# Expert item loop and row-store semaphores: fewer waits per trip, and the blank fill of spare expert rows counted on the row-store semaphores

A Trainium2 kernel in raw Bass, reviewed for correctness before it was run.

## The reference

~~~python
import jax, jax.numpy as jnp
from jax import lax
import numpy as np
D_MODEL = 1024
BATCH = 1
SEQ = 256
DEPTH = 1
DEC_BATCH = 8
DEC_SEQ = 16
PAST_LEN = 512
CHUNK = 64
D_CONV_A = D_MODEL
D_CONV_B = D_MODEL
K_A = 3
K_B = 31
N_GROUPS = 4
EXPERTS_PER_GROUP = 8
N_EXPERTS = N_GROUPS * EXPERTS_PER_GROUP
TOP_K_IN_GROUP = 2
D_EXPERT = D_MODEL // 2
RMS_EPS = 1e-6
LN_EPS = 1e-5
SPLITS = (D_CONV_A, 2 * D_CONV_A, 3 * D_CONV_A, 3 * D_CONV_A + D_CONV_B, 3 * D_CONV_A + 2 * D_CONV_B)
IN_COLS = 3 * D_CONV_A + 2 * D_CONV_B + 2 * D_MODEL
kernel_name = "hybrid_shortconv_conformer_hmoe_stream_step"
def rms_norm(x, g):
    x32 = x.astype(jnp.float32)
    y = x32 * lax.rsqrt(jnp.mean(x32 * x32, axis=-1, keepdims=True) + RMS_EPS)
    return y.astype(x.dtype) * g
def layer_norm(x, g, b):
    x32 = x.astype(jnp.float32)
    mu = jnp.mean(x32, axis=-1, keepdims=True)
    xc = x32 - mu
    var = jnp.mean(xc * xc, axis=-1, keepdims=True)
    return (xc * lax.rsqrt(var + LN_EPS)).astype(x.dtype) * g + b
def causal_depthwise_conv(u, buf, w):
    k = w.shape[0]
    full = jnp.concatenate([buf.astype(u.dtype), u], axis=1)
    y = lax.conv_general_dilated(full, w[:, None, :].astype(u.dtype), window_strides=(1,), padding='VALID',
                                 dimension_numbers=('NWC', 'WIO', 'NWC'), feature_group_count=u.shape[-1])
    return y, full[:, full.shape[1] - (k - 1):, :]
def mixer_block(x, buf_a, buf_b, norm1_g, w_in, gate_b, conv_a_w, w_out_a,
                conv_b_w, conv_b_b, ln_b_g, ln_b_b, w_out_b, b_out_b, w_o):
    xn = rms_norm(x, norm1_g)
    proj = jnp.einsum('btd,dc->btc', xn, w_in)
    b_a, c_a, h_a, glu_a, glu_b, g_in = jnp.split(proj, SPLITS, axis=-1)
    conv_a, new_a = causal_depthwise_conv(c_a * h_a, buf_a, conv_a_w)
    y_a = jnp.einsum('btc,cd->btd', b_a * conv_a, w_out_a)
    u_b = glu_a * jax.nn.sigmoid(glu_b)
    conv_b, new_b = causal_depthwise_conv(u_b, buf_b, conv_b_w)
    v_b = jax.nn.silu(layer_norm(conv_b + conv_b_b, ln_b_g, ln_b_b))
    y_b = jnp.einsum('btc,cd->btd', v_b, w_out_b) + b_out_b
    g_a, g_b = jnp.split(jax.nn.sigmoid(g_in + gate_b), 2, axis=-1)
    out = jnp.einsum('btd,de->bte', g_a * y_a + g_b * y_b, w_o)
    return x + out, new_a, new_b
def hier_moe(x, norm2_g, rg_w, rg_b, re_w, re_b, w_gate, w_up, w_down):
    bsz, t, d = x.shape
    xn = rms_norm(x, norm2_g).reshape(bsz * t, d)
    lg = jnp.einsum('nd,dg->ng', xn, rg_w).astype(jnp.float32) + rg_b.astype(jnp.float32)
    p_group = jax.nn.softmax(lg, axis=-1)
    p_top, grp = lax.top_k(p_group, 1)
    le = (jnp.einsum('nd,de->ne', xn, re_w).astype(jnp.float32) + re_b.astype(jnp.float32))
    le = le.reshape(-1, N_GROUPS, EXPERTS_PER_GROUP)
    le_sel = jnp.take_along_axis(le, grp[:, :, None], axis=1)[:, 0]
    top_l, top_i = lax.top_k(le_sel, TOP_K_IN_GROUP)
    w_top = jax.nn.softmax(top_l, axis=-1) * p_top
    expert_id = grp * EXPERTS_PER_GROUP + top_i
    combine = jnp.sum(jax.nn.one_hot(expert_id, N_EXPERTS, dtype=jnp.float32) * w_top[..., None], axis=1)
    combine = combine.astype(x.dtype)
    out = jnp.zeros_like(xn)
    for e in range(N_EXPERTS):
        hdn = jax.nn.silu(xn @ w_gate[e]) * (xn @ w_up[e])
        out = out + combine[:, e:e + 1] * (hdn @ w_down[e])
    return x + out.reshape(bsz, t, d)
def trunk(x, bufs_a, bufs_b, norm1_g, w_in, gate_b, conv_a_w, w_out_a, conv_b_w, conv_b_b,
          ln_b_g, ln_b_b, w_out_b, b_out_b, w_o, norm2_g, router_group_w, router_group_b,
          router_expert_w, router_expert_b, exp_w_gate, exp_w_up, exp_w_down, final_norm_g):
    new_a, new_b = [], []
    for l in range(DEPTH):
        x, na, nb = mixer_block(x, bufs_a[l], bufs_b[l], norm1_g[l], w_in[l], gate_b[l], conv_a_w[l],
                                w_out_a[l], conv_b_w[l], conv_b_b[l], ln_b_g[l], ln_b_b[l],
                                w_out_b[l], b_out_b[l], w_o[l])
        x = hier_moe(x, norm2_g[l], router_group_w[l], router_group_b[l], router_expert_w[l],
                     router_expert_b[l], exp_w_gate[l], exp_w_up[l], exp_w_down[l])
        new_a.append(na)
        new_b.append(nb)
    return rms_norm(x, final_norm_g), jnp.stack(new_a), jnp.stack(new_b)
def setup_inputs(seed: int = 0) -> dict:
    key = jax.random.key(seed)
    ks = jax.random.split(key, 32)
    f32 = jnp.float32
    nrm = lambda k, shape, s: jax.random.normal(k, shape, f32) * s
    L = DEPTH
    return {
        "x_prompt": nrm(ks[0], (BATCH, SEQ, D_MODEL), 1.0),
        "x_sample": nrm(ks[1], (DEC_BATCH, DEC_SEQ, D_MODEL), 1.0),
        "cache_conv_a": nrm(ks[2], (L, DEC_BATCH, K_A - 1, D_CONV_A), 1.0),
        "cache_conv_b": nrm(ks[3], (L, DEC_BATCH, K_B - 1, D_CONV_B), 1.0),
        "norm1_g": 1.0 + nrm(ks[4], (L, D_MODEL), 0.02),
        "w_in": nrm(ks[5], (L, D_MODEL, IN_COLS), D_MODEL ** -0.5),
        "gate_b": nrm(ks[6], (L, 2 * D_MODEL), 0.02),
        "conv_a_w": nrm(ks[7], (L, K_A, D_CONV_A), K_A ** -0.5),
        "w_out_a": nrm(ks[8], (L, D_CONV_A, D_MODEL), D_CONV_A ** -0.5),
        "conv_b_w": nrm(ks[9], (L, K_B, D_CONV_B), K_B ** -0.5),
        "conv_b_b": nrm(ks[10], (L, D_CONV_B), 0.02),
        "ln_b_g": 1.0 + nrm(ks[11], (L, D_CONV_B), 0.02),
        "ln_b_b": nrm(ks[12], (L, D_CONV_B), 0.02),
        "w_out_b": nrm(ks[13], (L, D_CONV_B, D_MODEL), D_CONV_B ** -0.5),
        "b_out_b": nrm(ks[14], (L, D_MODEL), 0.02),
        "w_o": nrm(ks[15], (L, D_MODEL, D_MODEL), D_MODEL ** -0.5),
        "norm2_g": 1.0 + nrm(ks[16], (L, D_MODEL), 0.02),
        "router_group_w": nrm(ks[17], (L, D_MODEL, N_GROUPS), D_MODEL ** -0.5),
        "router_group_b": nrm(ks[18], (L, N_GROUPS), 0.01),
        "router_expert_w": nrm(ks[19], (L, D_MODEL, N_EXPERTS), D_MODEL ** -0.5),
        "router_expert_b": nrm(ks[20], (L, N_EXPERTS), 0.01),
        "exp_w_gate": nrm(ks[21], (L, N_EXPERTS, D_MODEL, D_EXPERT), D_MODEL ** -0.5),
        "exp_w_up": nrm(ks[22], (L, N_EXPERTS, D_MODEL, D_EXPERT), D_MODEL ** -0.5),
        "exp_w_down": nrm(ks[23], (L, N_EXPERTS, D_EXPERT, D_MODEL), D_EXPERT ** -0.5),
        "final_norm_g": 1.0 + nrm(ks[24], (D_MODEL,), 0.02),
    }
def reference(x_prompt, x_sample, cache_conv_a, cache_conv_b, norm1_g, w_in, gate_b, conv_a_w, w_out_a,
              conv_b_w, conv_b_b, ln_b_g, ln_b_b, w_out_b, b_out_b, w_o, norm2_g, router_group_w,
              router_group_b, router_expert_w, router_expert_b, exp_w_gate, exp_w_up, exp_w_down,
              final_norm_g):
    weights = (norm1_g, w_in, gate_b, conv_a_w, w_out_a, conv_b_w, conv_b_b, ln_b_g, ln_b_b, w_out_b,
               b_out_b, w_o, norm2_g, router_group_w, router_group_b, router_expert_w, router_expert_b,
               exp_w_gate, exp_w_up, exp_w_down, final_norm_g)
    bsz = x_prompt.shape[0]
    zeros_a = jnp.zeros((DEPTH, bsz, K_A - 1, D_CONV_A), x_prompt.dtype)
    zeros_b = jnp.zeros((DEPTH, bsz, K_B - 1, D_CONV_B), x_prompt.dtype)
    y_prompt, new_a_prompt, new_b_prompt = trunk(x_prompt, zeros_a, zeros_b, *weights)
    y_sample, new_a_sample, new_b_sample = trunk(x_sample, cache_conv_a, cache_conv_b, *weights)
    return (y_prompt, y_sample, new_a_prompt, new_a_sample, new_b_prompt, new_b_sample)
_drawn_inputs = setup_inputs
def setup_inputs(seed=0):
    import zlib
    import numpy as np
    out = dict(_drawn_inputs(seed))
    spreads = {}
    factors = {'gate_b': 4.36,
     'ln_b_g': 10.735,
     'ln_b_b': 4.188,
     'b_out_b': 3.543,
     'router_group_b': 14.795,
     'router_expert_b': 11.376,
     'final_norm_g': 8.146,
     'norm2_g': 2.94}
    for name, (base, spread) in spreads.items():
        noise = np.random.default_rng([zlib.crc32(name.encode()), seed]).standard_normal(out[name].shape)
        drawn = base * np.exp(spread * noise) if base else spread * noise
        out[name] = __import__('jax').numpy.asarray(drawn.astype(out[name].dtype))
    for name, factor in factors.items():
        out[name] = (out[name] * factor).astype(out[name].dtype)
    return out
~~~

## The kernel before

This version passed the check below.

Parts that the change does not touch are left out, as marked.

~~~python
from contextlib import ExitStack
import concourse.bass as bass
from concourse import mybir
F32 = mybir.dt.float32
I32 = mybir.dt.int32
U32 = mybir.dt.uint32
BF16 = mybir.dt.bfloat16
ALU = mybir.AluOpType
ACT = mybir.ActivationFunctionType
AX = mybir.AxisListType
P = 128
def trunk_program(nc, x_prompt, x_sample, cache_a, cache_b, norm1_g, w_in, gate_b, conv_a_w, w_out_a, conv_b_w,
                  conv_b_b, ln_b_g, ln_b_b, w_out_b, b_out_b, w_o, norm2_g, group_w, group_b, expert_w, expert_b,
                  w_gate, w_up, w_down, final_g, y_prompt, y_sample, new_a_prompt, new_a_sample, new_b_prompt,
                  new_b_sample):
    D = x_prompt.shape[2]
    NP = x_prompt.shape[1]
    NS, TS = x_sample.shape[0], x_sample.shape[1]
    N = NP + NS * TS
    NT = N // P
    KB = D // P
    KA_TAPS, KB_TAPS = conv_a_w.shape[1], conv_b_w.shape[1]
    HA, HB = KA_TAPS - 1, KB_TAPS - 1
    NE, DE = w_gate.shape[1], w_gate.shape[3]
    NG = group_w.shape[2]
    EPG = NE // NG
    HK = DE // P
    T = 64
    HALF = 512
    RING = 6
    MAX_ITEMS = NE + 2 * N // T
    R = NG + NE
    BIG = 1.0e30
    PA = HA + NP
    SA = HA + TS
    PB, SB = HB + NP, HB + TS
    WA, WB = PA + NS * SA, PB + NS * SB
    SECTION = {"B": 0, "C": 1, "H": 2, "GA": 3, "GB": 4, "gA": 5, "gB": 6}
    CHUNKS = [("GB", 0), ("GA", 0), ("GB", 1), ("GA", 1), ("C", 0), ("H", 0), ("C", 1), ("H", 1), ("B", 0),
              ("B", 1), ("Wa", 0), ("Wa", 1), ("gA", 0), ("gA", 1), ("gB", 0), ("gB", 1), ("Wb", 0), ("Wb", 1),
              ("Wo", 0), ("Wo", 1)]
    NCH = len(CHUNKS)
    GROUPS = []
    for q, (s, half) in enumerate(CHUNKS):
        for j in range(NT if s == "Wo" else HALF // P):
            GROUPS.append((s, j if s == "Wo" else half * (HALF // P) + j, q))
    BY_ACT = ("GB", "C", "Wa", "gA", "gB")
    CHUNK_END = [1 + max(i for i, x in enumerate(GROUPS) if x[2] == q) for q in range(NCH)]
    NBANK = 4
    def group(s, m):
        return [i for i, x in enumerate(GROUPS) if x[0] == s and x[1] == m][0]
    AUX = [("vec", 0, "dve")]
# ... lines 53 to 55 left out
    OUT_TILES = ["ap", "as", "bp", "bs0", "bs1"]
# ... lines 57 to 63 left out
    V_CBB = V_CB + KB_TAPS
    V_LNG, V_LNB, V_BO = V_CBB + 1, V_CBB + 2, V_CBB + 3
    NV = V_BO + 1
    y_rows = nc.dram_tensor("expert_rows", (MAX_ITEMS * T, D), F32, kind="Internal").ap()
    with ExitStack() as ctx:
        def sb(name, shape, dt=F32):
            return ctx.enter_context(nc.sbuf_tensor(name, shape, dt))
        def sem(name):
            return ctx.enter_context(nc.semaphore(name))
        bank = [ctx.enter_context(nc.psum_tensor(f"bank{i}", [P, 512], F32)) for i in range(8)]
        ring = [sb(f"ring{i}", [P, 4096]) for i in range(RING)]
        x_tok = sb("x_tok", [P, NT, D])
        n_tok = sb("n_tok", [P, NT, D])
        merged = n_tok[:, :, :].rearrange("p t d -> p (t d)").rearrange("p (k n) -> p k n", n=N)
        tails = n_tok[:, :, :].rearrange("p t d -> p (t d)")[:, 0:KB * NS * (HA + HB)].rearrange(
            "p (k n) -> p k n", k=KB)
        xT = sb("xT", [P, KB, N])
# ... lines 81 to 83 left out
        cva = sb("cva", [P, KB, N])
        tmp = sb("tmp", [P, HALF // P, N])
        stage = sb("stage", [P, 2, D])
        vec = sb("vec", [P, KB, NV])
# ... lines 88 to 117 left out
        hidT = cvb[:, 7, 0:HK * T].rearrange("p (k t) -> p k t", k=HK)
        y_half = stage[:, 0, 0:HALF]
        rowsA = xT[:, :, :].rearrange("p k n -> p (k n)").rearrange("p (i d) -> p i d", d=D)
        rowsB = cva[:, :, :].rearrange("p k n -> p (k n)").rearrange("p (i d) -> p i d", d=D)
# ... lines 122 to 141 left out
        dve_grp = sem("dve_grp")
        aux_done = sem("aux_done")
        act_aux = sem("act_aux")
        dve_aux = sem("dve_aux")
        conv_b_ops = sem("conv_b_ops")
        conv_a_ops = sem("conv_a_ops")
        dve_chain = sem("dve_chain")
        centred = sem("centred")
        squared = sem("squared")
        scaled = sem("scaled")
        v_ready = sem("v_ready")
        gate_a_merged = sem("gate_a_merged")
        gate_b_merged = sem("gate_b_merged")
        stage_out = [sem(f"stage_out{i}") for i in range(2)]
        tails_ready = sem("tails_ready")
        masks_ready = sem("masks_ready")
        exp_in = sem("exp_in")
        exp_out = sem("exp_out")
        counts_ready = sem("counts_ready")
        tables_ready = sem("tables_ready")
        picked = sem("picked")
        pick_half = sem("pick_half")
        rem_ready = sem("rem_ready")
        gathered = sem("gathered")
        xe_ready = sem("xe_ready")
        gate_up_done = sem("gate_up_done")
        hid_turned = sem("hid_turned")
        hidT_ready = sem("hidT_ready")
        part_ready = [sem(f"part{i}_ready") for i in range(3)]
        rest_ready = sem("rest_ready")
        blank_ready = sem("blank_ready")
        blank_zero = sem("blank_zero")
        sig_ready = sem("sig_ready")
        hid_ready = sem("hid_ready")
        down_done = sem("down_done")
        y_ready = sem("y_ready")
        y_stored = [sem(f"y_stored{i}") for i in range(2)]
        slots_ready = sem("slots_ready")
        all_stored = sem("all_stored")
        rows_in = [sem(f"rows_in{i}") for i in range(2 * NT)]
        final_ready = sem("final_ready")
        y_out = sem("y_out")
        def wait_group_read(eng, g):
            by_act = GROUPS[g][0] in BY_ACT
            n = sum((x[0] in BY_ACT) == by_act for x in GROUPS[:g + 1])
            eng.wait_ge(act_grp if by_act else dve_grp, n)
        def wait_aux_read(eng, a):
            n = sum(x[2] == AUX[a][2] for x in AUX[:a + 1])
            eng.wait_ge(act_aux if AUX[a][2] == "act" else dve_aux, n)
        def slot_fill(q):
            return q % RING, 16 * (q // RING + 1)
        w_in_k = w_in.rearrange("l (k p) c -> p (l k) c", p=P)
        w_sq = {"Wa": w_out_a.rearrange("l (k p) c -> p (l k) c", p=P),
                "Wb": w_out_b.rearrange("l (k p) c -> p (l k) c", p=P),
                "Wo": w_o.rearrange("l (k p) c -> p (l k) c", p=P)}
        w_gu = {0: w_gate.rearrange("l e (k p) c -> (l e) p k c", p=P), 1: w_up.rearrange("l e (k p) c -> (l e) p k c", p=P)}
        w_dn = w_down.rearrange("l e (k p) c -> (l e) p k c", p=P)
        def wide(slot):
            return ring[slot][:, :].rearrange("p (k c) -> p k c", k=KB)
        def deep(slot):
            return ring[slot][:, :].rearrange("p (k c) -> p k c", k=HK)
# ... lines 203 to 224 left out
        OUT_ROWS = [HA, NS * HA, HB, NS // 2 * HB, NS // 2 * HB]
        nbs = new_b_sample.rearrange("l s h d -> (l s h) d")
        OUT_DST = [new_a_prompt.rearrange("l b h d -> (l b h) d"), new_a_sample.rearrange("l s h d -> (l s h) d"),
                   new_b_prompt.rearrange("l b h d -> (l b h) d"), nbs[0:NS // 2 * HB, :], nbs[NS // 2 * HB:, :]]
        ACT_AUX_NEW = sum(x[2] == "act" for x in AUX[:aux("mean")])
        WO_LAST = [[i for i, x in enumerate(GROUPS) if x == ("Wo", t, NCH - 1)][0] for t in range(NT)]
        XE = bank[0][:, 0:KB * T]
        G, U = bank[1][0:T, :], bank[1][T:2 * T, :]
        HT = bank[2][:, 0:HK * T]
        Y = bank[3]
        block = ctx.enter_context(nc.Block())
        @block.sync
        def _(sp):
# ... lines 238 to 240 left out
            for q, (s, half) in enumerate(CHUNKS):
                if q >= RING:
                    sp.wait_ge(grp_done, CHUNK_END[q - RING])
                src = w_sq[s][:, :, half * HALF:(half + 1) * HALF] if s in w_sq else \
                    w_in_k[:, :, SECTION[s] * D + half * HALF:SECTION[s] * D + (half + 1) * HALF]
                sp.dma_start(wide(q % RING), src).then_inc(weights_in[q % RING], 16)
            def expert_weights(e, par, first):
# ... lines 248 to 254 left out
                    sp.dma_start(dst, src[e, :, :, :] if first else
                                 src[bass.ds(e, 1), :, :, :].rearrange("e p k c -> p (e k) c"))\
                      .then_inc(weights_in[q % RING], 16)
            expert_weights(0, 0, True)
            expert_weights(1, 1, True)
            sp.wait_ge(tables_ready, 1)
            with sp.Fori(1, NE // 2) as pair:
                for par in range(2):
                    last_item = sp.value_load(table[0:1, bass.ds(pair * 2 + (NE + par - 1), 1)], min_val=1, max_val=MAX_ITEMS)
                    expert_weights(pair * 2 + par, par, False)
        @block.gpsimd
        def _(pool):
            pool.memset(ident[:], 0.0).then_inc(consts, 1)
            pool.memset(ones[:], 1.0).then_inc(consts, 1)
            pool.wait_ge(consts, 2)
            pool.affine_select(out=ident[:], in_=ident[:], pattern=[[1, P]], compare_op=ALU.not_equal, fill=1.0,
                               base=0, channel_multiplier=-1).then_inc(consts, 1)
            pool.affine_select(out=before[:], in_=ones[:], pattern=[[1, P]], compare_op=ALU.is_gt, fill=0.0,
                               base=0, channel_multiplier=-1).then_inc(consts, 1)
            pool.iota(iota[:], pattern=[[1, T]], base=0, channel_multiplier=0,
                      allow_small_or_imprecise_dtypes=True).then_inc(consts, 1)
            pool.iota(down_rank, pattern=[[-1, NE]], base=NE, channel_multiplier=0,
                      allow_small_or_imprecise_dtypes=True).then_inc(consts, 1)
            pool.memset(ua_k[:, :, 0:HA], 0.0).then_inc(hist_zero, 1)
            pool.memset(ub_k[:, :, 0:HB], 0.0).then_inc(hist_zero, 1)
            for a in (aux("xT", KB - 2), aux("xT", KB - 1)):
                wait_aux_read(pool, a)
            pool.memset(n_tok[:, NT - 1, :], 0.0).then_inc(blank_zero, 1)
            wait_group_read(pool, group("GA", KB - 1))
            pool.wait_ge(blank_zero, 1)
            pool.dma_start(y_rows[NE * T:MAX_ITEMS * T, :].rearrange("(a p) d -> p a d", p=P),
                           n_tok[:, NT - 1, :].unsqueeze(1).to_broadcast([P, (MAX_ITEMS - NE) * T // P, D]))\
                .then_inc(blank_ready, 16)
            wait_group_read(pool, group("H", KB - 1))
            for m in range(KB):
                for src, first, last_col, h in ((ua_k[:, m, PA:WA], 0, SA, HA), (ub_k[:, m, PB:WB], NS * HA, SB, HB)):
                    pool.tensor_copy(tails[:, m, first:first + NS * h].rearrange("p (s n) -> p s n", s=NS),
                                     src.rearrange("p (s n) -> p s n", s=NS)[:, :, last_col - h:last_col])\
                        .then_inc(tails_ready, 1)
            for m in range(KB):
                wait_group_read(pool, group("Wa", m))
                wait_group_read(pool, group("gA", m))
                pool.tensor_tensor(merged[:, m, :], merged[:, m, :], tmp[:, m % 4, :], ALU.mult)\
                    .then_inc(gate_a_merged, 1)
            for m in range(KB):
                pool.wait_ge(gate_a_merged, m + 1)
                wait_group_read(pool, group("Wb", m))
                pool.tensor_tensor(merged[:, m, :], merged[:, m, :], cva[:, m, :], ALU.add).then_inc(gate_b_merged, 1)
            for i in range(NT):
                pool.wait_ge(part_ready[0], i + 1)
                pool.tensor_tensor(n_tok[:, i, :], n_tok[:, i, :], parts[0][:, i, :], ALU.subtract)\
                    .then_inc(rest_ready, 1)
            for i in range(NT):
                pool.wait_ge(part_ready[1], i + 1)
                pool.tensor_tensor(parts[2][:, i, :], n_tok[:, i, :], parts[1][:, i, :], ALU.subtract)\
                    .then_inc(part_ready[2], 1)
            pool.wait_ge(tables_ready, 1)
            pool.wait_ge(blank_ready, 16)
            items = pool.value_load(table[0:1, 2 * NE:2 * NE + 1], min_val=NE, max_val=MAX_ITEMS)
            with pool.Fori(0, items) as i:
                pool.wait_ge(y_ready, i + 1)
                for h in range(2):
                    pool.dma_start(y_rows[bass.ds(i * T, T), h * HALF:(h + 1) * HALF], y_half[h * T:(h + 1) * T, :])\
                        .then_inc(y_stored[h], 16)
            pool.wait_ge(slots_ready, 1)
            pool.wait_ge(all_stored, 1)
            for i in range(NT):
                for c in range(2):
                    pool.indirect_dma_start(
                        out=(rowsA if c == 0 else rowsB)[:, i, :], out_offset=None, in_=y_rows,
                        in_offset=bass.IndirectOffsetOnAxis(ap=slot_u32[c][:, i:i + 1], axis=0))\
                        .then_inc(rows_in[2 * i + c], 16)
        @block.scalar
        def _(act):
            rows = [(V_N1, norm1_g), (V_GATE, gate_b.rearrange("l (a d) -> (l a) d", d=D)),
                    (V_CA, conv_a_w.rearrange("l k d -> (l k) d")), (V_CB, conv_b_w.rearrange("l k d -> (l k) d")),
                    (V_CBB, conv_b_b), (V_LNG, ln_b_g), (V_LNB, ln_b_b), (V_BO, b_out_b)]
            for r, src in rows:
                act.dma_start(stage[r:r + src.shape[0], 0, :], src).then_inc(vec_in, 16)
            act.wait_ge(x_in, 32)
            for i in range(NT):
                act.activation(cva[:, :, :].rearrange("p k n -> p (k n)")[:, i * D:(i + 1) * D], x_tok[:, i, :],
                               ACT.Square, accum_out=small[:, i:i + 1]).then_inc(ssq_ready, 1)
            act.wait_ge(root_in, 1)
            act.activation(small[:, 8:8 + NT], small[:, 4:4 + NT], ACT.Sqrt).then_inc(root_out, 1)
            def read_aux(a):
                name, j, eng = AUX[a]
                if eng != "act":
# ... lines 343 to 365 left out
                       .then_inc(act_aux, 1)
                    if half == 1:
                        wait_aux_read(act, a)
                        act.dma_start(OUT_DST[t], stage[0:n, t % 2, :]).then_inc(stage_out[t % 2], 16)
                elif name == "x2T":
                    act.activation(xT[:, j, :], b[:, 0:N], ACT.Copy).then_inc(act_aux, 1)
            for a in range(aux("ca")):
                read_aux(a)
            act.wait_ge(weights_in[1], 16)
            act.dma_start(stage[0:NS * HA, 1, :], cache_a.rearrange("l s h d -> (l s h) d")).then_inc(cache_in, 16)
            act.dma_start(cvb[0:NS // 2 * HB, :, :].rearrange("p k n -> p (k n)")[:, 0:2 * D].rearrange(
                "p (t d) -> p t d", t=2), cache_b.rearrange("l (t s) h d -> (l s h) t d", t=2))\
                .then_inc(cache_in, 16)
            for g, (s, m, q) in enumerate(GROUPS):
                if g == group("GB", 4):
                    for a in range(aux("ca"), aux("new", 0)):
                        read_aux(a)
                if s in BY_ACT:
                    act.wait_ge(grp_done, g + 1)
                    b = bank[g % NBANK][:, 0:N]
                    if s == "GB":
                        if m >= 4:
                            wait_group_read(act, group("GA", m - 4))
                        act.activation(tmp[:, m % 4, :], b, ACT.Sigmoid).then_inc(act_grp, 1)
                    elif s == "C":
                        wait_group_read(act, group("GA", m + 4) if m < 4 else group("H", m - 4))
                        act.activation(tmp[:, m % 4, :], b, ACT.Copy).then_inc(act_grp, 1)
                    elif s == "Wa":
                        if m == 0:
                            act.wait_ge(aux_done, aux("mean"))
                            act.wait_ge(blank_ready, 16)
                        act.activation(merged[:, m, :], b, ACT.Copy).then_inc(act_grp, 1)
                    elif s == "gA":
                        if m < 4:
                            wait_group_read(act, group("H", m + 4))
                        else:
                            act.wait_ge(gate_a_merged, m - 3)
                        act.activation(tmp[:, m % 4, :], b, ACT.Sigmoid, bias=vec[:, m, V_GATE:V_GATE + 1])\
                           .then_inc(act_grp, 1)
                    else:
                        act.activation(cva[:, m, :], b, ACT.Sigmoid, bias=vec[:, m, V_GATE + 1:V_GATE + 2])\
                           .then_inc(act_grp, 1)
                if g == group("B", 3):
                    for a in range(aux("new", 0), aux("mean")):
                        read_aux(a)
                if g == group("gB", 3):
                    for k in range(KB):
                        act.wait_ge(centred, k + 1)
                        act.activation(sq[:, k, :], cvb[:, k, :], ACT.Square).then_inc(squared, 1)
            act.wait_ge(conv_b_ops, 2 * KB * KB_TAPS)
            act.wait_ge(act_aux, ACT_AUX_NEW)
            act.dma_start(g2, norm2_g.to_broadcast([P, D])).then_inc(g_in, 16)
            act.dma_start(gf, final_g.rearrange("(a d) -> a d", a=1).to_broadcast([P, D])).then_inc(g_in, 16)
            act.dma_start(rw[:, :, 0:NG], group_w.rearrange("l (k p) g -> p (l k) g", p=P)).then_inc(rw_in, 16)
            act.dma_start(rw[:, :, NG:R], expert_w.rearrange("l (k p) g -> p (l k) g", p=P)).then_inc(rw_in, 16)
            act.dma_start(rbias[:, 0:NG], group_b.to_broadcast([P, NG])).then_inc(rw_in, 16)
            act.dma_start(rbias[:, NG:R], expert_b.to_broadcast([P, NE])).then_inc(rw_in, 16)
            act.wait_ge(root_in, 2)
            act.activation(sq[:, 0, :], sq[:, 1, :], ACT.Sqrt).then_inc(root_out, 1)
            for k in range(KB):
                act.wait_ge(scaled, k + 1)
                act.activation(cvb[:, k, :], cvb[:, k, :], ACT.Silu, scale=vec[:, k, V_LNG:V_LNG + 1],
                               bias=vec[:, k, V_LNB:V_LNB + 1]).then_inc(v_ready, 1)
            for i in range(NT):
                wait_group_read(act, WO_LAST[i])
                if i:
                    act.wait_ge(ssq_ready, NT + i)
                act.activation(junk, x_tok[:, i, :], ACT.Square, accum_out=small[:, i:i + 1]).then_inc(ssq_ready, 1)
            act.wait_ge(root_in, 3)
            act.activation(small[:, 8:8 + NT], small[:, 4:4 + NT], ACT.Sqrt).then_inc(root_out, 1)
            for a in range(aux("x2T", 0), aux("logit")):
                read_aux(a)
            for i in range(NT):
                act.wait_ge(aux_done, aux("x2T", KB - 1) + 1)
                act.activation(parts[0][:, i, :], n_tok[:, i, :], ACT.Copy).then_inc(part_ready[0], 1)
            act.wait_ge(exp_in, 1)
            act.activation(gexp, gexp, ACT.Exp).then_inc(exp_out, 1)
            act.activation(dexp, dexp, ACT.Exp).then_inc(exp_out, 1)
            for i in range(NT):
                act.wait_ge(rest_ready, i + 1)
                act.activation(parts[1][:, i, :], n_tok[:, i, :], ACT.Copy).then_inc(part_ready[1], 1)
            act.wait_ge(tables_ready, 1)
            items = act.value_load(table[0:1, 2 * NE:2 * NE + 1], min_val=NE, max_val=MAX_ITEMS)
            xe_f = xe.rearrange("p k t -> p (k t)")
            act.wait_ge(gathered, 1)
            act.activation(xe_f, XE, ACT.Copy).then_inc(xe_ready, 1)
            with act.Fori(0, items) as i:
                act.wait_ge(gate_up_done, i + 1)
                act.wait_ge(hid_ready, i)
                act.activation(sig, G, ACT.Silu).then_inc(sig_ready, 1)
                act.wait_ge(hid_turned, i + 1)
                act.activation(hidT.rearrange("p k t -> p (k t)"), HT, ACT.Copy).then_inc(hidT_ready, 1)
                act.wait_ge(gathered, i + 2)
                act.activation(xe_f, XE, ACT.Copy).then_inc(xe_ready, 1)
            for i in range(NT):
                act.wait_ge(final_ready, i + 1)
                if i:
                    act.wait_ge(ssq_ready, 2 * NT + i)
                act.activation(junk, x_tok[:, i, :], ACT.Square, accum_out=small[:, 16 + i:17 + i]).then_inc(ssq_ready, 1)
            act.wait_ge(root_in, 4)
            act.activation(small[:, 24:24 + NT], small[:, 20:20 + NT], ACT.Sqrt).then_inc(root_out, 1)
            for i in range(NT):
                act.wait_ge(normed, 2 * NT + i + 1)
                dst = y_prompt[0, i * P:(i + 1) * P, :] if i < NP // P else y_sample.rearrange("s t d -> (s t) d")
                act.dma_start(dst, n_tok[:, i, :]).then_inc(y_out, 16)
            act.wait_ge(y_out, 16 * NT)
            act.wait_ge(stage_out[0], 48)
            act.wait_ge(stage_out[1], 32)
        @block.vector
        def _(dve):
            chain = [0]
            def link(ins):
                chain[0] += 1
                ins.then_inc(dve_chain, 1)
                dve.wait_ge(dve_chain, chain[0])
            def rms_scale(n_ssq, n_root, src, mid, root, inv):
                dve.wait_ge(ssq_ready, n_ssq)
                dve.tensor_scalar(mid, src, 1.0 / D, 1e-6, ALU.mult, ALU.add).then_inc(root_in, 1)
                dve.wait_ge(root_out, n_root)
                link(dve.reciprocal(inv, root))
            rms_scale(NT, 1, small[:, 0:NT], small[:, 4:4 + NT], small[:, 8:8 + NT], small[:, 12:12 + NT])
            for i in range(NT):
                dve.tensor_scalar(n_tok[:, i, :], x_tok[:, i, :], small[:, 12 + i:13 + i], None, ALU.mult)\
                   .then_inc(normed, 1)
            def read_aux(a):
# ... lines 491 to 600 left out
            for i in range(NT):
                dve.scalar_tensor_tensor(n_tok[:, i, :], x_tok[:, i, :], small[:, 12 + i:13 + i], g2,
                                         ALU.mult, ALU.mult).then_inc(normed, 1)
            for a in range(aux("x2T", 0), aux("logit")):
# ... lines 605 to 608 left out
            link(dve.tensor_tensor(lg, bank[4 + a % 4][:, 0:NT * R].rearrange("p (i r) -> p i r", i=NT),
                                   rbias.unsqueeze(1).to_broadcast([P, NT, R]), ALU.add))
            dve.tensor_copy(small[:, 42:43], small[:, 12:13]).then_inc(dve_aux, 1)
            def spread(col, n):
                return col.unsqueeze(2).to_broadcast([P, NT, n])
            def first_max(values, n, best, hot_out, ta):
                link(dve.tensor_reduce(best, values, AX.X, ALU.max))
                link(dve.tensor_tensor(ta, values, spread(best, n), ALU.is_equal))
                link(dve.tensor_tensor(ta, ta, down_rank[:, 0:n].unsqueeze(1).to_broadcast([P, NT, n]), ALU.mult))
                link(dve.tensor_reduce(psum_g, ta, AX.X, ALU.max))
                link(dve.tensor_tensor(hot_out, ta, spread(psum_g, n), ALU.is_equal))
# ... lines 620 to 624 left out
            for i in range(NT):
                gh = ghot[:, i, :].unsqueeze(2).to_broadcast([P, NG, EPG])
                gp = gpen[:, i, :].unsqueeze(2).to_broadcast([P, NG, EPG])
                lei = le[:, i, :].rearrange("p (g e) -> p g e", g=NG)
                link(dve.tensor_tensor(lei, lg[:, i, NG:R].rearrange("p (g e) -> p g e", g=NG), gh, ALU.mult))
# ... lines 630 to 656 left out
            dve.tensor_copy(table[:], b[0:1, 0:2 * NE + 1]).then_inc(tables_ready, 1)
            link(dve.tensor_tensor(t0, t0, base_slot.unsqueeze(1).to_broadcast([P, NT, NE]), ALU.add))
            for c in range(2):
                link(dve.tensor_tensor(t1, t0, hot[c], ALU.mult))
                link(dve.tensor_reduce(slot_f[c], t1, AX.X, ALU.add))
                link(dve.tensor_copy(slot_rem[:, c, :], slot_f[c]))
                link(dve.tensor_copy(slot_u32[c], slot_f[c]))
            dve.tensor_copy(small[:, 44:45], small[:, 12:13]).then_inc(slots_ready, 1)
            def pick_tokens():
                for i in range(NT):
                    dve.tensor_scalar(pick[:, i, :], iota[:, :], slot_rem[:, 0, i:i + 1], None, ALU.is_equal)\
                       .then_inc(pick_half, 1)
                for i in range(NT):
                    dve.wait_ge(pick_half, pick_base + i + 1)
                    last = dve.scalar_tensor_tensor(pick[:, i, :], iota[:, :], slot_rem[:, 1, i:i + 1],
                                                    pick[:, i, :], ALU.is_equal, ALU.add)
                last.then_inc(picked, 1)
                dve.wait_ge(picked, pick_n + 1)
                dve.tensor_scalar(slot_rem, slot_rem, -float(T), None, ALU.add).then_inc(rem_ready, 1)
                dve.wait_ge(rem_ready, pick_n + 1)
            dve.wait_ge(tables_ready, 1)
            dve.wait_ge(stage_out[0], 48)
            items = dve.value_load(table[0:1, 2 * NE:2 * NE + 1], min_val=NE, max_val=MAX_ITEMS)
            pick_base, pick_n = 0, 0
            pick_tokens()
            dve.wait_ge(gathered, 1)
            pick_base, pick_n = NT, 1
            pick_tokens()
            with dve.Fori(0, items) as i:
                dve.wait_ge(sig_ready, i + 1)
                dve.wait_ge(hid_turned, i)
                dve.tensor_tensor(hid, U, sig, ALU.mult).then_inc(hid_ready, 1)
                dve.wait_ge(gathered, i + 2)
                pick_base, pick_n = NT * i + 2 * NT, i + 2
                pick_tokens()
                dve.wait_ge(down_done, i + 1)
                for h in range(2):
                    dve.wait_ge(y_stored[h], 16 * i)
                dve.tensor_copy(y_half, Y[:, :]).then_inc(y_ready, 1)
            for h in range(2):
                dve.wait_ge(y_stored[h], 16 * items)
            dve.tensor_copy(small[:, 45:46], small[:, 12:13]).then_inc(all_stored, 1)
            for i in range(NT):
                for c in range(2):
                    dve.wait_ge(rows_in[2 * i + c], 16)
                    rows = (rowsA if c == 0 else rowsB)[:, i, :]
                    ins = dve.scalar_tensor_tensor(x_tok[:, i, :], rows, coef[c][:, i:i + 1], x_tok[:, i, :],
                                                   ALU.mult, ALU.add)
                    if c == 0:
                        link(ins)
                    else:
                        ins.then_inc(final_ready, 1)
            rms_scale(3 * NT, 4, small[:, 16:16 + NT], small[:, 20:20 + NT], small[:, 24:24 + NT], small[:, 28:28 + NT])
            for i in range(NT):
                dve.scalar_tensor_tensor(n_tok[:, i, :], x_tok[:, i, :], small[:, 28 + i:29 + i], gf,
                                         ALU.mult, ALU.mult).then_inc(normed, 1)
        @block.tensor
        def _(pe):
            def start_aux(a):
                if a >= 4:
                    wait_aux_read(pe, a - 4)
                return bank[4 + a % 4]
            def end_aux(ins):
                ins.then_inc(aux_done, 1)
            pe.wait_ge(consts, 6)
            pe.wait_ge(vec_in, 16 * 8)
            b = start_aux(aux("vec"))
            for m in range(KB):
                last = pe.transpose(b[:, m * NV:(m + 1) * NV], stage[0:NV, 0, m * P:(m + 1) * P], ident[0:NV, 0:NV])
            end_aux(last)
            for k in range(KB):
                b = start_aux(aux("xT", k))
                for i in range(NT):
                    pe.wait_ge(normed, i + 1)
                    last = pe.transpose(b[:, i * P:(i + 1) * P], n_tok[:, i, k * P:(k + 1) * P], ident[:, :])
                end_aux(last)
            def cached_rows():
# ... lines 734 to 803 left out
            for k in range(KB):
                b = start_aux(aux("x2T", k))
                for i in range(NT):
                    pe.wait_ge(normed, NT + i + 1)
                    last = pe.transpose(b[:, i * P:(i + 1) * P], n_tok[:, i, k * P:(k + 1) * P], ident[:, :])
                end_aux(last)
            for a in (aux("x2T", KB - 1), aux("x2T", KB - 2)):
# ... lines 811 to 819 left out
            b = start_aux(aux("pos"))
            for i in range(NT):
                for j in range(i + 1):
                    pe.matmul(b[:, i * NE:(i + 1) * NE], before[:, :] if j == i else ones[:, :], both_hot[:, j, :],
                              start=(j == 0), stop=(j == i))
            for j in range(NT):
                last = pe.matmul(b[0:NE, NT * NE:NT * NE + 1], both_hot[:, j, :], ones[:, 0:1],
                                 start=(j == 0), stop=(j == NT - 1))
            end_aux(last)
            pe.wait_ge(counts_ready, 1)
            b = start_aux(aux("table"))
            pe.matmul(b[0:1, 0:NE], ntile, ident[0:NE, 0:NE], start=True, stop=True)
            pe.matmul(b[0:1, NE:2 * NE], ntile, before[0:NE, 0:NE], start=True, stop=True)
            pe.matmul(b[0:1, 2 * NE:2 * NE + 1], ntile, ones[0:NE, 0:1], start=True, stop=True)
            end_aux(pe.matmul(b[:, 2 * NE + 1:3 * NE + 1], ntile_b, before[0:NE, 0:NE], start=True, stop=True))
            def gather(blocks):
                for k in blocks:
                    for c in range(3):
                        for i in range(NT):
                            last = pe.matmul(XE[:, k * T:(k + 1) * T], parts[c][:, i, k * P:(k + 1) * P],
                                             pick[:, i, :], start=(c == 0 and i == 0), stop=(c == 2 and i == NT - 1))
                if KB - 1 in blocks:
                    last.then_inc(gathered, 1)
            pe.wait_ge(picked, 1)
            for part in part_ready:
                pe.wait_ge(part, NT)
            wait_group_read(pe, len(GROUPS) - 1)
            gather(range(KB))
            def item(i, slots, filled):
                pe.wait_ge(xe_ready, i + 1)
                pe.wait_ge(hid_ready, i)
                pe.wait_ge(weights_in[slots[0]], filled[0])
                pe.wait_ge(weights_in[slots[1]], filled[1])
                for k in range(KB):
                    for dst, slot in ((G, slots[0]), (U, slots[1])):
                        last = pe.matmul(dst, xe[:, k, :], wide(slot)[:, k, :], start=(k == 0), stop=(k == KB - 1))
                last.then_inc(gate_up_done, 1)
                pe.wait_ge(picked, i + 2)
                gather(range(KB // 2 - 1))
                pe.wait_ge(hid_ready, i + 1)
                gather([KB // 2 - 1])
                for k in range(HK):
                    last = pe.transpose(HT[:, k * T:(k + 1) * T], hid[:, k * P:(k + 1) * P], ident[0:T, 0:T])
                last.then_inc(hid_turned, 1)
                gather(range(KB // 2, KB))
                pe.wait_ge(hidT_ready, i + 1)
                pe.wait_ge(y_ready, i)
                pe.wait_ge(weights_in[slots[2]], filled[2])
                for k in range(HK):
                    for h in range(2):
                        last = pe.matmul(Y[h * T:(h + 1) * T, :], hidT[:, k, :],
                                         deep(slots[2])[:, k, h * HALF:(h + 1) * HALF],
                                         start=(k == 0), stop=(k == HK - 1))
                last.then_inc(down_done, 1)
            pe.wait_ge(tables_ready, 1)
            with pe.Fori(0, NE // 2) as pair:
                for par in range(2):
                    e = pair * 2 + par
                    n = pe.value_load(table[0:1, bass.ds(e, 1)], min_val=1, max_val=N // T)
                    first = pe.value_load(table[0:1, bass.ds(e + NE, 1)], min_val=0, max_val=MAX_ITEMS - 1)
                    qs = [NCH + 3 * par + c for c in range(3)]
                    slots = [q % RING for q in qs]
                    filled = [pair * 16 + 16 * (q // RING + 1) for q in qs]
                    with pe.Fori(0, n) as j:
                        item(first + j, slots, filled)
_INS = ["x_prompt", "x_sample", "cache_conv_a", "cache_conv_b", "norm1_g", "w_in", "gate_b", "conv_a_w", "w_out_a",
        "conv_b_w", "conv_b_b", "ln_b_g", "ln_b_b", "w_out_b", "b_out_b", "w_o", "norm2_g", "router_group_w",
        "router_group_b", "router_expert_w", "router_expert_b", "exp_w_gate", "exp_w_up", "exp_w_down",
        "final_norm_g"]
def kernel(**inputs):
    import numpy as np
    import concourse.bacc as bacc
    from concourse.bass_utils import run_bass_kernel_spmd
    nc = bacc.Bacc("TRN2", target_bir_lowering=False, num_devices=1)
    arrays, args = {}, []
    for name in _INS:
        a = np.ascontiguousarray(inputs[name])
        arrays[f"in_{name}"] = a
        args.append(nc.dram_tensor(f"in_{name}", a.shape, mybir.dt.from_np(a.dtype), kind="ExternalInput").ap())
    xp, xs, ca, cb = (inputs[n].shape for n in _INS[:4])
    outs = [xp, xs, (ca[0], xp[0]) + tuple(ca[2:]), ca, (cb[0], xp[0]) + tuple(cb[2:]), cb]
    for i, shape in enumerate(outs):
        args.append(nc.dram_tensor(f"out_{i}", tuple(shape), F32, kind="ExternalOutput").ap())
# ... lines 903 to 906 left out
~~~

## The change

The change trims the synchronisation of the expert loop. It drops four per-trip waits that other waits of the same trip or the trip before already imply: two on `hid_ready`, one on `hid_turned` and one on `y_ready`. It also retires the `blank_ready` semaphore. The zero fill of the spare rows of `y_rows` becomes two half-width DMAs that raise `y_stored[0]` and `y_stored[1]`, and later thresholds on those semaphores move up by 16.

~~~diff
--- before.py
+++ after.py
@@ -168,9 +168,8 @@
         hid_turned = sem("hid_turned")
         hidT_ready = sem("hidT_ready")
         part_ready = [sem(f"part{i}_ready") for i in range(3)]
         rest_ready = sem("rest_ready")
-        blank_ready = sem("blank_ready")
         blank_zero = sem("blank_zero")
         sig_ready = sem("sig_ready")
         hid_ready = sem("hid_ready")
         down_done = sem("down_done")
@@ -281,11 +280,13 @@
                 wait_aux_read(pool, a)
             pool.memset(n_tok[:, NT - 1, :], 0.0).then_inc(blank_zero, 1)
             wait_group_read(pool, group("GA", KB - 1))
             pool.wait_ge(blank_zero, 1)
-            pool.dma_start(y_rows[NE * T:MAX_ITEMS * T, :].rearrange("(a p) d -> p a d", p=P),
-                           n_tok[:, NT - 1, :].unsqueeze(1).to_broadcast([P, (MAX_ITEMS - NE) * T // P, D]))\
-                .then_inc(blank_ready, 16)
+            for h in range(2):
+                pool.dma_start(
+                    y_rows[NE * T:MAX_ITEMS * T, h * HALF:(h + 1) * HALF].rearrange("(a p) d -> p a d", p=P),
+                    n_tok[:, NT - 1, 0:HALF].unsqueeze(1).to_broadcast([P, (MAX_ITEMS - NE) * T // P, HALF]))\
+                    .then_inc(y_stored[h], 16)
             wait_group_read(pool, group("H", KB - 1))
             for m in range(KB):
                 for src, first, last_col, h in ((ua_k[:, m, PA:WA], 0, SA, HA), (ub_k[:, m, PB:WB], NS * HA, SB, HB)):
                     pool.tensor_copy(tails[:, m, first:first + NS * h].rearrange("p (s n) -> p s n", s=NS),
@@ -308,9 +309,10 @@
                 pool.wait_ge(part_ready[1], i + 1)
                 pool.tensor_tensor(parts[2][:, i, :], n_tok[:, i, :], parts[1][:, i, :], ALU.subtract)\
                     .then_inc(part_ready[2], 1)
             pool.wait_ge(tables_ready, 1)
-            pool.wait_ge(blank_ready, 16)
+            for h in range(2):
+                pool.wait_ge(y_stored[h], 16)
             items = pool.value_load(table[0:1, 2 * NE:2 * NE + 1], min_val=NE, max_val=MAX_ITEMS)
             with pool.Fori(0, items) as i:
                 pool.wait_ge(y_ready, i + 1)
                 for h in range(2):
@@ -392,9 +394,10 @@
                         act.activation(tmp[:, m % 4, :], b, ACT.Copy).then_inc(act_grp, 1)
                     elif s == "Wa":
                         if m == 0:
                             act.wait_ge(aux_done, aux("mean"))
-                            act.wait_ge(blank_ready, 16)
+                            for h in range(2):
+                                act.wait_ge(y_stored[h], 16)
                         act.activation(merged[:, m, :], b, ACT.Copy).then_inc(act_grp, 1)
                     elif s == "gA":
                         if m < 4:
                             wait_group_read(act, group("H", m + 4))
@@ -450,9 +453,8 @@
             act.wait_ge(gathered, 1)
             act.activation(xe_f, XE, ACT.Copy).then_inc(xe_ready, 1)
             with act.Fori(0, items) as i:
                 act.wait_ge(gate_up_done, i + 1)
-                act.wait_ge(hid_ready, i)
                 act.activation(sig, G, ACT.Silu).then_inc(sig_ready, 1)
                 act.wait_ge(hid_turned, i + 1)
                 act.activation(hidT.rearrange("p k t -> p (k t)"), HT, ACT.Copy).then_inc(hidT_ready, 1)
                 act.wait_ge(gathered, i + 2)
@@ -683,19 +685,18 @@
             pick_base, pick_n = NT, 1
             pick_tokens()
             with dve.Fori(0, items) as i:
                 dve.wait_ge(sig_ready, i + 1)
-                dve.wait_ge(hid_turned, i)
                 dve.tensor_tensor(hid, U, sig, ALU.mult).then_inc(hid_ready, 1)
                 dve.wait_ge(gathered, i + 2)
                 pick_base, pick_n = NT * i + 2 * NT, i + 2
                 pick_tokens()
                 dve.wait_ge(down_done, i + 1)
                 for h in range(2):
-                    dve.wait_ge(y_stored[h], 16 * i)
+                    dve.wait_ge(y_stored[h], 16 * i + 16)
                 dve.tensor_copy(y_half, Y[:, :]).then_inc(y_ready, 1)
             for h in range(2):
-                dve.wait_ge(y_stored[h], 16 * items)
+                dve.wait_ge(y_stored[h], 16 * items + 16)
             dve.tensor_copy(small[:, 45:46], small[:, 12:13]).then_inc(all_stored, 1)
             for i in range(NT):
                 for c in range(2):
                     dve.wait_ge(rows_in[2 * i + c], 16)
@@ -846,9 +847,8 @@
             wait_group_read(pe, len(GROUPS) - 1)
             gather(range(KB))
             def item(i, slots, filled):
                 pe.wait_ge(xe_ready, i + 1)
-                pe.wait_ge(hid_ready, i)
                 pe.wait_ge(weights_in[slots[0]], filled[0])
                 pe.wait_ge(weights_in[slots[1]], filled[1])
                 for k in range(KB):
                     for dst, slot in ((G, slots[0]), (U, slots[1])):
@@ -862,9 +862,8 @@
                     last = pe.transpose(HT[:, k * T:(k + 1) * T], hid[:, k * P:(k + 1) * P], ident[0:T, 0:T])
                 last.then_inc(hid_turned, 1)
                 gather(range(KB // 2, KB))
                 pe.wait_ge(hidT_ready, i + 1)
-                pe.wait_ge(y_ready, i)
                 pe.wait_ge(weights_in[slots[2]], filled[2])
                 for k in range(HK):
                     for h in range(2):
                         last = pe.matmul(Y[h * T:(h + 1) * T, :], hidT[:, k, :],
~~~

## The check

The check is the build for the chip, then a run in the instruction-level simulator with its race detector on. The run must end, and the outputs must be finite and agree with the reference within bounds. The ways it can end:

A. it passes
B. a data race: two accesses to the same memory (SBUF, PSUM or DRAM) that nothing orders, a PSUM bank conflict among them
C. a semaphore race: a wait that different increments can meet, or an increment or clear that is not ordered with a wait and can change what the wait sees
D. deadlock or hang: instructions wait on each other for ever, whether the build finds the cycle, the simulator stops, or the run times out
E. NaN or inf turns up in an output or on the way
F. wrong values: finite, but they differ from the reference by more than the check allows
G. a read of memory that was never written or still holds another tile's data, or an access out of bounds
H. the build refuses the kernel: no space, an operand or instruction that the hardware rules do not allow, or a check of the builder such as low-precision accumulation
I. the chip stops the program with an error

## The review, before the run

The shapes are N = 384, NT = 3, NE = 32, T = 64 and MAX_ITEMS = 44. A removed wait is safe only if another chain carries the same order, so each one is traced below.

**PE, `hid_ready >= i` before G and U (bank 1).** The hazard is item i's matmuls overwriting G and U while ACT or DVE still reads item i-1.
- In item i-1, PE already passed `pe.wait_ge(hid_ready, i + 1)`, which there means `hid_ready >= i`.
- That increment comes from the DVE op that reads U. It follows `sig_ready`, so ACT's read of G is covered too.
- `first + j` runs consecutively across experts, so the previous PE item is always i-1. Safe.

**ACT, `hid_ready >= i` before writing `sig`.** DVE must have read the previous `sig`.
- In trip i-1, ACT waited `hid_turned >= i`.
- PE raises `hid_turned` only after its own wait on `hid_ready >= i`. Safe.

**DVE, `hid_turned >= i` before writing `hid`.** PE must have finished transposing the previous `hid`.
- In trip i-1, DVE waited `gathered >= i+1`. PE's last gather matmul raises it, and that matmul is issued after the transposes.
- Trip i-1 also waited `down_done >= i`, which is later still.
- This needs in-order PE completion, which `last.then_inc(gathered, 1)` already assumes for a whole run of matmuls. Safe.

**PE, `y_ready >= i` before Y (bank 3).** This place deserves the least trust, because the remaining order runs through DVE program order.
- In item i, PE waits `hid_ready >= i+1` before the transposes, and so before Y.
- DVE raises that count from trip i's `hid` op, queued after trip i-1's `dve.tensor_copy(y_half, Y[:, :])`.
- It must hold that a later DVE increment implies earlier DVE ops are finished. The passing version relies on this in `pick_tokens`: only the third `pick` write carries `picked`, yet PE reads all three.
- The hazard is a write after a read on another engine. It is not the same-engine read-after-write that `link` guards. Safe.

**Counts on `y_stored[h]`.**
- The blank fill brings each semaphore to 16. Store k brings it to 16 + 16(k+1).
- DVE trip i needs stores 0..i-1 finished, which is 16i + 16, as written.
- Trip 0 waits for 16, already met by the fill. The final wait `16 * items + 16` covers all stores, at most 720.

**Semaphore ordering.**
- Pool waits for 16 on both before its loop, so fill and stores never share a semaphore in flight.
- The first store needs `y_ready`, reached through DVE, PE's `down_done` and ACT's `hidT_ready`. It therefore follows ACT's wait for 16 at `Wa`.
- Store i+1 needs DVE trip i+1, which first waits for store i. No wait can be met by a foreign increment.
- `y_ready` keeps Pool as its waiter, and DVE cannot raise it again until that store has landed.

**Blank fill.**
- The destination is rows 2048..2815, seen as [128, 6, 512] per half. The source is [128, 512] broadcast to the same shape.
- Both halves read columns 0..511 of a tile fully zeroed by the memset, behind `blank_zero`.
- The column halves are disjoint, as the loop's paired stores already are.
- ACT waits for both halves before `merged` overwrites `n_tok`. `tails` ends at element 2048, below tile NT-1.
- The indirect reads follow `all_stored`, which is behind both fill and stores.

**Other buffers.** `xe`, `hidT`, HT, XE, `pick` and `y_half` keep their guards: `xe_ready`, `hidT_ready`, `gathered` and `y_stored`.

**Deadlock.** Waits are only removed or shifted together with their increments, and no new cycle appears.

**Build.** No shown line still uses `blank_ready`. The reused name `h` is always rebound before use. Arithmetic and numerics are unchanged.

Chances: A 90%, B 4%, C 2%, D 1%, E 0.5%, F 0.5%, G 0.5%, H 1%, I 0.5%.

Forecast: A

## The result

The version passed the check.

## Which parts matter

Each of these was run through the same check:

- the change without its part at lines 694 to 697 (from `dve.wait_ge(y_stored[h], 16 * i)`) of the kernel before: failed with a data race ("RaceCondition: Single-core race (core 0) / WRITE(stage) without proper synchronization with prior op READ(stage) that updates y_stored0 to 32, but this WRITE only waited on y_stored0 >= 16. The prior op is SDMA packets on SWDGE queue 0 (qPoolDynamic) engines 0,1,2,3,4,5,6,7,8,9,10,11,12,13,14,15 (#2 on engine 0). / Prior Instruction I-286 :  PL DMACopy out=[dt.float32@expert_rows_set:R[Pool_tmp_284][[1024, 64], [1, 512]], R64[Pool_bcreg1_lo:Pool_bcreg1_hi]] in=[dt.float32@stage_set:[[2048, 64], [1, 512]], R64[Pool_bcreg1_lo:Pool_bcreg1_hi]] queue=qPoolDy")

## Why

**Counts on `y_stored[h]`.** This is the only place where numbers moved, and a run with a part left out decides it.
- The fill now raises each semaphore to 16, and the store of item k raises it to 16 + 16(k + 1).
- DVE trip i overwrites `y_half`, so stores 0 to i-1 must have finished reading it. That value is 16i + 16, as in `dve.wait_ge(y_stored[h], 16 * i + 16)`.
- With the old thresholds kept, trip 1 waits for 16, which the fill alone supplies. Store 0 finishes at 32.
- The failed run says this: the write to `stage` "only waited on y_stored0 >= 16", while the prior read "updates y_stored0 to 32". `y_half` is `stage[:, 0, 0:HALF]`, so this is the buffer concerned.

The part left out also held the final wait, `16 * items + 16`. With `16 * items`, `all_stored` could rise one store early, and the indirect reads of `y_rows` could then meet the last store. That half alone: not run.

**Fill against stores.** The fill covers rows 2048 to 2815, which items 32 to 43 also write.
- Pool waits `pool.wait_ge(y_stored[h], 16)` for both halves before its loop.
- DVE trip 0 waits for the same 16 before it raises the first `y_ready`.
- Store i+1 needs the next `y_ready`, which follows DVE's wait for store i. So at most one DMA per semaphore is in flight, and each threshold has one meaning.

**Fill source.** Both halves read columns 0 to 511 of the zeroed `n_tok[:, NT - 1, :]`. ACT waits for 16 on both semaphores at `Wa`, m = 0, before it writes `merged` over that tile. Waiting for `y_stored[0]` only would leave the second fill free to read overwritten bytes (not run).

**The four removed waits.** Each old order survives through another chain.
- PE, G and U: item i-1 already waited `pe.wait_ge(hid_ready, i + 1)` with its own index, which is `hid_ready >= i`. The inner loops pass `first + j`, so item i-1 is the previous one.
- ACT, `sig`: trip i-1 waited for `hid_turned >= i`, which PE raises only after its own wait for `hid_ready >= i`.
- DVE, `hid`: trip i-1 waited for `gathered >= i + 1` and `down_done >= i`. PE raises both after that item's transposes.
- PE, Y: item i waits for `hid_ready >= i + 1` before the Y matmuls. DVE raises that from an op queued after trip i-1's `dve.tensor_copy(y_half, Y[:, :])`.

The last chain is the thinnest, since it needs a later DVE completion to cover an earlier DVE read. If `hid` were computed on another engine, or the Y matmuls moved ahead of that wait, nothing shown would hold PE off bank 3 (not run).

**What the evidence does not settle.** The pass shows that the detector accepted all these chains together. No run removes a surviving link one at a time, so which links are load-bearing rests on reading the code, apart from the raised threshold inside the trip. Whether the change is faster is not shown.

## On a chip

The pass leaves open whether real engine timing honours the same-engine order that one removed wait now leans on: DVE finishing its read of Y before the next `hid` increment. The chain given above for `hid` also uses PE finishing its transposes before a later matmul's increment, but a second chain carries that order: ACT waits for `hid_turned >= i` in trip i-1 before it raises `sig_ready` to i + 1, for which DVE waits before it writes `hid`. The PSUM page of the Trainium skill says that a real overlap on one bank and quadrant raises an error and mostly gives readers wrong data, and that matmuls complete in program order, which supports the PE order. For the DVE order, the VectorE page of the Trainium skill gives a measured model, not a vendor statement: a Vector instruction whose PSUM input starts in another quadrant than the last PSUM read starts when every earlier Vector instruction has finished. Here Y starts at partition 0 and U at partition 64, so the model supports that order for these operands.

## The review in hindsight

The forecast of a pass was right. The step that decided it was writing out the value after each event: "Store k brings it to 16 + 16(k+1)" and "DVE trip i needs stores 0..i-1 finished, which is 16i + 16". The run with the old thresholds failed at that spot, one store behind.

Tracing each removed wait to a named surviving wait with its index, including the shift between `i + 1` in one trip and `i` in the next, closed the other places.

The review put its least trust in the Y bank. The run shown instead points to the thresholds as a place with no slack. That is a matter of emphasis: the review also worked the counts through with numbers.

One small gap is that it did not ask which waits are now redundant. For example, Pool's wait for 16 before its loop is also implied through DVE trip 0 and `y_ready`. This does not affect the forecast.

## What to carry to other kernels

When one more DMA is counted on an existing semaphore, write the value after every increment and raise every later threshold that counts the old ones; a threshold left behind is met one transfer early, as the failed run shows. Where a wait counts only some of a semaphore's DMAs, keep no uncounted DMA in flight on that semaphore beside the counted ones, since the DMA page of the Trainium skill warns that a second one's early increments can fill the first one's count. Before dropping a wait in a loop, name the wait of this trip or the previous one that still carries the order, with its index.
